# A change to a kernel

A Trainium2 kernel in raw Bass. Each change is traced through the code before it is run; then its result is given, and at the end why.

## The inputs

From the reference program:

~~~python
D_MODEL = 1024
BATCH = 1
SEQ = 1024
DEPTH = 1
DEC_BATCH = 1
DEC_SEQ = 32
PAST_LEN = 512
CHUNK = 64
D_MIX = D_MODEL
CONV_W = D_MIX // 2
CONV_GROUPS = 8
CONV_GROUP_DIM = CONV_W // CONV_GROUPS
CONV_K = 3
M_HEADS = 4
M_DV = (D_MIX - CONV_W) // M_HEADS
M_DK = M_DV // 2
D_FF = ((8 * D_MODEL // 3 + 127) // 128) * 128
N_IN = 3 * CONV_W + 2 * M_HEADS * M_DK + 2 * M_HEADS * M_DV + 2 * M_HEADS
EPS = 1e-6
kernel_name = 'hybrid_conv_mlstm_macaron_stream_step'
_drawn_inputs = setup_inputs
def setup_inputs(seed: int = 0) -> dict:
    key = jax.random.key(seed)
    ks = jax.random.split(key, 32)
    nrm = lambda k, shape, s: jax.random.normal(k, shape, jnp.float32) * s
    gain = lambda k, shape: 1.0 + 0.05 * jax.random.normal(k, shape, jnp.float32)
    b_f = jnp.linspace(3.0, 6.0, M_HEADS, dtype=jnp.float32)[None, :] + nrm(ks[13], (DEPTH, M_HEADS), 0.1)
    return {
        'x_prompt': nrm(ks[0], (BATCH, SEQ, D_MODEL), 1.0),
        'x_sample': nrm(ks[1], (DEC_BATCH, DEC_SEQ, D_MODEL), 1.0),
        'cache_conv': nrm(ks[2], (DEPTH, DEC_BATCH, CONV_K - 1, CONV_W), 1.0),
        'state_C': nrm(ks[3], (DEPTH, DEC_BATCH, M_HEADS, M_DK, M_DV), 0.1),
        'state_n': jnp.abs(nrm(ks[4], (DEPTH, DEC_BATCH, M_HEADS, M_DK), 0.5)),
        'state_m': nrm(ks[5], (DEPTH, DEC_BATCH, M_HEADS), 0.5),
        'ffn1_norm': gain(ks[6], (DEPTH, D_MODEL)),
        'ffn1_w_gate': nrm(ks[7], (DEPTH, D_MODEL, D_FF), D_MODEL ** -0.5),
        'ffn1_w_up': nrm(ks[8], (DEPTH, D_MODEL, D_FF), D_MODEL ** -0.5),
        'ffn1_w_down': nrm(ks[9], (DEPTH, D_FF, D_MODEL), D_FF ** -0.5),
        'mix_norm': gain(ks[10], (DEPTH, D_MODEL)),
        'w_in': nrm(ks[11], (DEPTH, D_MODEL, N_IN), D_MODEL ** -0.5),
        'b_igate': nrm(ks[12], (DEPTH, M_HEADS), 0.1),
        'b_fgate': b_f,
        'conv_w': nrm(ks[14], (DEPTH, CONV_K, CONV_W), 0.5),
        'conv_b': nrm(ks[15], (DEPTH, CONV_W), 0.01),
        'g_conv': gain(ks[16], (DEPTH, CONV_GROUPS, CONV_GROUP_DIM)),
        'g_mlstm': gain(ks[17], (DEPTH, M_HEADS, M_DV)),
        'w_out': nrm(ks[18], (DEPTH, D_MIX, D_MODEL), D_MIX ** -0.5),
        'ffn2_norm': gain(ks[19], (DEPTH, D_MODEL)),
        'ffn2_w_gate': nrm(ks[20], (DEPTH, D_MODEL, D_FF), D_MODEL ** -0.5),
        'ffn2_w_up': nrm(ks[21], (DEPTH, D_MODEL, D_FF), D_MODEL ** -0.5),
        'ffn2_w_down': nrm(ks[22], (DEPTH, D_FF, D_MODEL), D_FF ** -0.5),
        'final_norm': gain(ks[23], (D_MODEL,)),
    }
def setup_inputs(seed=0):
    import zlib
    import numpy as np
    out = dict(_drawn_inputs(seed))
    spreads = {}
    factors = {'state_C': 3.776, 'state_m': 3.798, 'conv_b': 7.932, 'g_mlstm': 3.979, 'ffn2_norm': 3.574}
    for name, (base, spread) in spreads.items():
        noise = np.random.default_rng([zlib.crc32(name.encode()), seed]).standard_normal(out[name].shape)
        drawn = base * np.exp(spread * noise) if base else spread * noise
        out[name] = __import__('jax').numpy.asarray(drawn.astype(out[name].dtype))
    for name, factor in factors.items():
        out[name] = (out[name] * factor).astype(out[name].dtype)
    return out
~~~

## The kernel

This version passes the check below. Parts that the changes do not touch are left out, as marked.

~~~python
import numpy as np
import concourse.bass as bass
from concourse import mybir
from contextlib import ExitStack
FP32 = mybir.dt.float32
FP32R = mybir.dt.float32r
BF16 = mybir.dt.bfloat16
ALU = mybir.AluOpType
ACT = mybir.ActivationFunctionType
D_MODEL = 1024
SEQ = 1024
DEC_SEQ = 32
TOKENS = SEQ + DEC_SEQ
P = 128
KT = D_MODEL // P
D_FF = ((8 * D_MODEL // 3 + 127) // 128) * 128
FT = D_FF // P
BLOCKS = 3
BLK = TOKENS // BLOCKS
CONV_W = D_MODEL // 2
CT = CONV_W // P
HEADS = 4
PAIRS = HEADS // 2
DV = (D_MODEL - CONV_W) // HEADS
DK = DV // 2
CHUNK = 128
CHUNKS = SEQ // CHUNK
EPS = 1e-6
N_IN = 3 * CONV_W + 2 * HEADS * DK + 2 * HEADS * DV + 2 * HEADS
COL_Q = 3 * CONV_W
COL_GATES = N_IN - 2 * HEADS
# ... lines 32 to 38 stand in the diff
    pass
def norm_semaphores(sh):
    sh.squared = sh.sem("squared")
    sh.square_added = sh.sem("square_added")
    sh.stats_done = sh.sem("stats_done")
    sh.root_step = sh.sem("root_step")
    sh.reciprocal_ready = sh.sem("reciprocal_ready")
    sh.root_ready = sh.sem("root_ready")
    sh.scaled = sh.sem("scaled")
    sh.norm_high = sh.sem("norm_high")
    sh.norm_low = sh.sem("norm_low")
def norm_buffers(sb):
    norm = Shared()
    norm.square = sb("square", [P, 2, BLK], FP32)
    norm.square_sum = sb("square_sum", [P, BLK], FP32)
    norm.mean_square = sb("mean_square", [P, BLK], FP32)
    norm.root_work = sb("root_work", [P, BLK], FP32)
    norm.inv_rms = sb("inv_rms", [P, BLK], FP32)
# ... lines 57 to 63 stand in the diff
                   ACT.Square).then_inc(sh.squared, 1)
def norm_squares(act, sh, n, ready, before):
# ... lines 66 to 68 left out
def norm_act_squaring(act, sh, n, ready, before):
    def square(k):
        act.wait_ge(ready, before + k + 1)
        norm_square(act, sh, n + 1, k)
    norm_root_act(act, sh, n)
    if n < NORM_FINAL:
        norm_split_act(act, sh, n, square)
    else:
# ... lines 77 to 86 stand in the diff
        if k:
            pool.tensor_tensor(sh.norm.square_sum[:, :], sh.norm.square_sum[:, :], sh.norm.square[:, i % 2, :],
                               ALU.add).then_inc(sh.square_added, 1)
# ... lines 90 to 97 stand in the diff
    mean, root, work = sh.norm.mean_square[:, :], sh.norm.inv_rms[:, :], sh.norm.root_work[:, :]
    dve.wait_ge(sh.stats_done, n + 1)
    if n >= 1:
        dve.wait_ge(sh.scaled, KT * n)
        dve.wait_ge(sh.root_step, 4 * n)
    dve.tensor_scalar(mean, bank[:, 0:BLK], EPS, None, ALU.add).then_inc(sh.root_step, 1)
    dve.wait_ge(sh.root_step, 4 * n + 1)
    dve.reciprocal(work, mean).then_inc(sh.reciprocal_ready, 1)
    dve.wait_ge(sh.root_ready, n + 1)
# ... lines 107 to 131 left out
def norm_split_act(act, sh, n, also=None):
# ... lines 133 to 144 left out
def norm_dve(dve, sh, n, bank, gain):
    norm_root_dve(dve, sh, n, bank)
    if n >= NORM_FINAL:
        norm_scale(dve, sh, n, gain)
    else:
        norm_split_dve(dve, sh, n, gain)
def norm_act(act, sh, n, also=None):
    norm_root_act(act, sh, n)
    if n < NORM_FINAL:
        norm_split_act(act, sh, n, also)
def products(pe, out, w_hi, w_lo, in_hi, in_lo, first=True, last=True, low_ready=None):
    pe.matmul(out, w_hi, in_hi, start=first, stop=False)
    if low_ready is not None:
        pe.matmul(out, w_lo, in_hi, start=False, stop=False)
        pe.wait_ge(*low_ready)
        return pe.matmul(out, w_hi, in_lo, start=False, stop=last)
    pe.matmul(out, w_hi, in_lo, start=False, stop=False)
    return pe.matmul(out, w_lo, in_hi, start=False, stop=last)
# ... lines 163 to 174 stand in the diff
    f.view = {"gate": w_gate.rearrange("(k p) n -> p k n", p=P), "up": w_up.rearrange("(k p) n -> p k n", p=P),
              "down": w_down.rearrange("(f p) n -> p f n", p=P)}
    f.loaded = {w: [sh.sem(f"{name}_{w}_loaded{j}") for j in range(2)] for w in KINDS}
    f.high = {w: sh.sem(f"{name}_{w}_high") for w in KINDS}
    f.low = {w: sh.sem(f"{name}_{w}_low") for w in KINDS}
    return f
def weight_load(sp, sh, f, w, tile, j):
    dst = sh.raw[SLOT[w, j]]
    if w == "down":
        src = f.view[w][:, bass.ds(tile, 1), :].rearrange("p f n -> p (f n)")
        sp.dma_start(dst, src).then_inc(f.loaded[w][j], 16)
    else:
        sp.dma_start(dst.rearrange("p (k n) -> p k n", n=P),
                     f.view[w][:, :, bass.ds(tile * P, P)]).then_inc(f.loaded[w][j], 16)
def weight_high(act, sh, f, w, j, pair):
    act.wait_ge(f.loaded[w][j], pair * 16 + 16)
    act.activation(sh.w_hi[SLOT[w, j]], sh.raw[SLOT[w, j]], ACT.Copy).then_inc(f.high[w], 1)
def weight_low(dve, sh, f, w, j, pair):
    dve.wait_ge(f.high[w], pair * 2 + j + 1)
    dve.tensor_tensor(sh.w_lo[SLOT[w, j]], sh.raw[SLOT[w, j]], sh.w_hi[SLOT[w, j]].bitcast(FP32),
                      ALU.subtract).then_inc(f.low[w], 1)
# ... lines 196 to 202 stand in the diff
        s = Shared()
        s.gate_done = sh.sem(f"{name}_gate_done")
        s.up_done = sh.sem(f"{name}_up_done")
        s.silu_ready = sh.sem(f"{name}_silu_ready")
        s.hidden_ready = sh.sem(f"{name}_hidden_ready")
# ... lines 208 to 210 left out
        s.x_added = sh.sem(f"{name}_x_added")
        sh.x_added = s.x_added
        block = sh.block
# ... lines 214 to 221 left out
        def _(sp):
            with sp.Fori(1, PAIRS_F) as pair:
                for w, j in FIRST_TILES:
                    sp.wait_ge(f.low[w], pair * 2 + (j - 1))
                    weight_load(sp, sh, f, w, pair * 2 + j, j)
            if following:
                following.loads(sp)
        @block.gpsimd
        def _(pool):
            if following:
                following.clears(pool)
            for b in range(BLOCKS):
# ... lines 234 to 245 stand in the diff
                act.activation(h_hi[:, j, :], hidden[:, j, :], ACT.Copy).then_inc(s.hidden_high, 1)
            def body(pair, first, last):
                for b in range(BLOCKS):
# ... lines 249 to 255 left out
                        weight_high(act, sh, f, "down", 1, pair)
                    if last and b == 1:
# ... lines 258 to 268 stand in the diff
                        weight_high(act, sh, f, "up", 0, pair + 1)
# ... lines 270 to 276 stand in the diff
                following.late_high(act)
            norm_squares(act, sh, out_norm + 2, s.x_added, (ROUNDS - 1) * 8)
            norm_act(act, sh, out_norm + 1)
        @block.vector
        def _(dve):
            def hidden_of(r, j):
                step = r * 2 + j
                dve.wait_ge(s.silu_ready, step + 1)
                dve.wait_ge(s.up_done, step + 1)
                if not (isinstance(r, int) and r == 0):
                    dve.wait_ge(s.hidden_low, step - 1)
                dve.tensor_tensor(hidden[:, j, :], silu[:, j, :], up_bank[j][:, 0:BLK], ALU.mult
                                  ).then_inc(s.hidden_ready, 1)
# ... lines 290 to 299 stand in the diff
                                             ).then_inc(s.x_added, 1)
            def body(pair, first, last):
                for b in range(BLOCKS):
                    r = pair * 3 + b
                    if b == 0 and not first:
                        weight_low(dve, sh, f, "gate", 1, pair)
                        weight_low(dve, sh, f, "up", 1, pair)
                        weight_low(dve, sh, f, "down", 0, pair)
# ... lines 308 to 317 stand in the diff
                        weight_low(dve, sh, f, "up", 0, pair + 1)
                    if following and last and b == 2:
# ... lines 320 to 327 left out
        def _(pe):
            def gate_up(pair, r, b, j, first, last):
                step = r * 2 + j
# ... lines 331 to 358 stand in the diff
                                    sh.w_lo[SLOT["down", j]][:, col], h_hi[:, j, :], h_lo[:, j, :], j == 0, j == 1,
                                    low_ready)
                for j in range(2):
                    step = r * 2 + j
                    pe.wait_ge(s.hidden_high, step + 1)
# ... lines 364 to 534 stand in the diff
    out = sh.raw
    transposed = sh.sem("y_transposed")
    copied_dve = sh.sem("y_copied_dve")
    copied_act = sh.sem("y_copied_act")
    stored = [sh.sem(f"y_stored{i}") for i in range(4)]
    count = [P] * (SEQ // P) + [DEC_SEQ]
    by_act = range(2, 5)
    by_dve = [sum(u not in by_act for u in range(t + 1)) for t in range(TILES)]
    block = sh.block
    @block.scalar
    def _(act):
        for t, n in enumerate(count):
            if t == 2:
                norm_act(act, sh, NORM_FINAL + 2)
            act.wait_ge(transposed, t + 1)
            if t >= 4:
                act.wait_ge(stored[t % 4], 16 * (t // 4))
            if t in by_act:
                act.activation(out[t % 4][0:n, 0:512], pairs[t % 3][0][0:n, :], ACT.Copy)
            act.activation(out[t % 4][0:n, 512:1024], pairs[t % 3][1][0:n, :], ACT.Copy).then_inc(copied_act, 1)
    @block.vector
    def _(dve):
        for t, n in enumerate(count):
            if t == 2:
                norm_dve(dve, sh, NORM_FINAL + 2, sh.bank[7], V_FINAL)
            if t in by_act:
                continue
            dve.wait_ge(transposed, t + 1)
            if t >= 4:
                dve.wait_ge(stored[t % 4], 16 * (t // 4))
            dve.tensor_copy(out[t % 4][0:n, 0:512], pairs[t % 3][0][0:n, :]).then_inc(copied_dve, 1)
    @block.tensor
    def _(pe):
# ... lines 568 to 580 left out
    def _(sp):
        for t, n in enumerate(count):
            sp.wait_ge(copied_dve, by_dve[t])
            sp.wait_ge(copied_act, t + 1)
            dst = y_prompt[t * P:(t + 1) * P, :] if t < SEQ // P else y_sample
            sp.dma_start(dst, out[t % 4][0:n, :]).then_inc(stored[t % 4], 16)
        for i in range(4):
            sp.wait_ge(stored[i], 16 * ((TILES - 1 - i) // 4 + 1))
def shared_tensors(nc, ctx):
    def sb(n, shape, dt):
        return ctx.enter_context(nc.sbuf_tensor(n, shape, dt))
    sh = Shared()
    sh.sem = lambda name: ctx.enter_context(nc.semaphore(name))
    sh.bank = [ctx.enter_context(nc.psum_tensor(f"bank{i}", [P, 512], FP32)) for i in range(8)]
    sh.x = sb("x", [P, 12, TOKENS], FP32)
    sh.in_hi = sb("in_hi", [P, KT, TOKENS], FP32R)
    sh.in_lo = sb("in_lo", [P, KT, TOKENS], FP32R)
    sh.raw_first = sb("raw", [P, 3, D_MODEL], FP32)
    sh.w_hi_first = sb("w_hi", [P, 3, D_MODEL], FP32R)
    sh.w_lo_first = sb("w_lo", [P, 3, D_MODEL], FP32R)
    sh.raw, sh.w_hi, sh.w_lo = ([a[:, i, :] for i in range(3)]
                                for a in (sh.raw_first, sh.w_hi_first, sh.w_lo_first))
    sh.vectors = sb("vectors", [P, V_END], FP32)
    sh.ident = sb("ident", [P, P], FP32)
    sh.ident16 = sb("ident16", [P, P], BF16)
    sh.mask = sb("mask", [P, P], BF16)
    sh.mean_all = sb("mean_all", [P, P], FP32)
    sh.mean_group = sb("mean_group", [P, P], FP32)
    sh.head_row = sb("head_row", [HEADS, HEADS, P], FP32)
    sh.pair_rows = sb("pair_rows", [HEADS, PAIRS, P], FP32)
    sh.gate_bias = sb("gate_bias", [36, 1], FP32)
    sh.max_before = sb("max_before", [HEADS, GROUPS], FP32)
# ... lines 613 to 616 left out
    m.view = w_in.rearrange("(k p) n -> p k n", p=P)
# ... lines 618 to 670 left out
    o.view = w_out.rearrange("(k p) n -> p k n", p=P)
# ... lines 672 to 712 left out
    o.w_halves, o.load, o.w_high, o.w_low, o.mix_high_of, o.mix_low_of, o.add = (
        w_halves, load, w_high, w_low, mix_high, mix_low, add)
# ... lines 715 to 717 left out
PADDED = TOKENS + 4
# ... lines 719 to 729 left out
        def sb(n, shape, dt=FP32):
            return ctx.enter_context(nc.sbuf_tensor(f"mix_{n}", shape, dt))
        def sem(n):
            return sh.sem(f"mix_{n}")
        rows = sb("rows", [P, 5, PADDED])
# ... lines 735 to 793 left out
        s.mean_ready = sem("mean_ready")
# ... lines 795 to 817 left out
        block = sh.block
# ... lines 819 to 1471 left out
        sh.norm = next_norm
ROW_STEPS = 20
def out_phase(nc, sh, o, f):
    block = sh.block
    before = {("gate", 0): 2, ("up", 0): 0, ("gate", 1): 1, ("up", 1): 3, ("down", 0): 4, ("down", 1): 5}
    @block.sync
    def _(sp):
        sp.wait_ge(o.low, KT)
        for w, j in FIRST_TILES:
            weight_load(sp, sh, f, w, j, j)
    @block.gpsimd
    def _(pool):
        for b in range(BLOCKS):
            norm_add(pool, sh, NORM_FFN2 + b)
# ... lines 1486 to 1499 left out
    def _(dve):
# ... lines 1501 to 1521 left out
    def _(pe):
# ... lines 1523 to 1541 left out
def encoder_kernel(nc, args, outs):
    with ExitStack() as ctx:
        sh = shared_tensors(nc, ctx)
        sh.block = ctx.enter_context(nc.Block())
        def lines(name, pattern, **sizes):
            return args[name].rearrange(pattern, **sizes)
        vector_rows = [
# ... lines 1549 to 1553 left out
        def columns(ap):
            return ap.rearrange("(n a) -> n a", a=1)
        x_parked = nc.dram_tensor("x_parked", (P, KT, TOKENS), FP32, kind="Internal").ap()
        f1, f2 = (ffn_weights(sh, n, args[f"{n}_w_gate"], args[f"{n}_w_up"], args[f"{n}_w_down"])
                  for n in ("ffn1", "ffn2"))
# ... lines 1559 to 1567 stand in the diff
            with ExitStack() as hidden_ctx:
# ... lines 1569 to 1577 left out
            def more_buffers():
                return wide_buffers(sh, lambda n, shape, dt: mix_ctx.enter_context(nc.sbuf_tensor(f"ffn2_{n}", shape, dt)))
            mixer_phase(nc, sh, m, o, heads(args["state_C"]), head_columns(args["state_n"]), x_parked, conv_out,
                        conv_rows(outs["prompt_conv"]), heads(outs["prompt_C"]), head_columns(outs["prompt_n"]),
                        columns(outs["prompt_m"]),
# ... lines 1583 to 1589 stand in the diff
          "ffn1_w_up", "ffn1_w_down", "mix_norm", "w_in", "b_igate", "b_fgate", "conv_w", "conv_b", "g_conv",
# ... lines 1591 to 1596 left out
def kernel(**inputs):
# ... lines 1598 to 1601 left out
        for _ in range(ones):
            ap = ap[0]
        return ap
    arrays, args, outs = {}, {}, {}
# ... lines 1606 to 1610 left out
        args[name] = inner(ap, ones)
    for name, shape, ones in OUTPUTS:
        outs[name] = inner(nc.dram_tensor(f"out_{name}", shape, FP32, kind="ExternalOutput").ap(), ones)
# ... lines 1614 to 1616 left out
~~~

## The check

Each version is built for the chip and then run in the instruction-level simulator with its race detector on. The run must end, and the outputs must be finite and agree with the reference within bounds. A version can fail by a data race, a semaphore race, a deadlock, NaN or inf, wrong values, a read of memory that it has not written, or a refusal by the build. The simulator fills memory that was never written with NaN and refuses most reads of bytes that still belong to an earlier tile. The race detector takes semaphore waits and drains, with what follows from them, as order. Queue order serves between TensorE's matmuls and transposes, except in the row-tile case below; on another engine it does not order a compute instruction's write after an earlier compute instruction's read, whatever the distance. It also counts as data races, when nothing orders them, two engines on one PSUM bank and 32-partition quadrant, reads included; two matmuls from different row tiles of one tiling mode into one bank and quadrant; and two Pool instructions in which different Q7 cores both read or both write the same 16 partitions, the cores being counted from each operand's start partition. A wait on an engine's compute instruction covers its earlier compute instructions. Most reads of SBUF or PSUM bytes last written under another tensor's name are refused, padding included.

## Change 1, to the kernel above

~~~diff
--- before.py
+++ after.py
@@ -32,7 +32,7 @@
 NEG = -1e30
 V_FFN1, V_MIX, V_FFN2, V_FINAL, V_CONVW, V_CONVB, V_GCONV, V_GMLSTM, V_CACHE, V_END = (
     0, 8, 16, 24, 32, 44, 48, 52, 56, 64)
-NORM_FFN1, NORM_MIX, NORM_FFN2, NORM_FINAL = range(0, 4 * BLOCKS, BLOCKS)
+NORM_MIX, NORM_FFN2, NORM_FINAL = range(0, 3 * BLOCKS, BLOCKS)
 def block_columns(b):
     return slice(b * BLK, (b + 1) * BLK)
 class Shared:
@@ -57,7 +57,7 @@
     norm.normed = sb("normed", [P, 3, BLK], FP32)
     return norm
 def norm_square(act, sh, n, k):
-    i = (n - 1) * KT + k
+    i = n * KT + k
     if i >= 2:
         act.wait_ge(sh.square_added, i - 1)
     act.activation(sh.norm.square[:, i % 2, :], sh.x[:, k, block_columns(n % BLOCKS)],
@@ -77,10 +77,10 @@
         for k in range(KT):
             square(k)
 def norm_add(pool, sh, n):
-    if n >= 2:
+    if n:
         pool.wait_ge(sh.stats_done, n)
     for k in range(KT):
-        i = (n - 1) * KT + k
+        i = n * KT + k
         pool.wait_ge(sh.squared, i + 1)
         if i:
             pool.wait_ge(sh.square_added, i)
@@ -90,8 +90,9 @@
         else:
             pool.tensor_copy(sh.norm.square_sum[:, :], sh.norm.square[:, i % 2, :]).then_inc(sh.square_added, 1)
 def norm_stats(pe, sh, n, bank):
-    pe.wait_ge(sh.square_added, n * KT)
-    pe.wait_ge(sh.root_step, 4 * (n - 1) + 1)
+    pe.wait_ge(sh.square_added, (n + 1) * KT)
+    if n:
+        pe.wait_ge(sh.root_step, 4 * (n - 1) + 1)
     pe.matmul(bank[:, 0:BLK], sh.mean_all[:, :], sh.norm.square_sum[:, :],
               start=True, stop=True).then_inc(sh.stats_done, 1)
 def norm_root_dve(dve, sh, n, bank):
@@ -163,12 +164,17 @@
 KINDS = ("gate", "up", "down")
 SLOT = {("gate", 0): 0, ("up", 0): 1, ("gate", 1): 2, ("up", 1): 3, ("down", 0): 4, ("down", 1): 5}
 FIRST_TILES = (("gate", 0), ("up", 0), ("gate", 1), ("up", 1), ("down", 0), ("down", 1))
-def wide_buffers(sh, sb):
+def wide_buffers(sh, sb, over=lambda n, shape, dt: None):
+    sh.late_tokens = over("late_tokens", [P, 3, D_MODEL], FP32)
     norm = norm_buffers(sb)
-    for a, kind in ((sh.raw, "raw"), (sh.w_hi, "w_hi"), (sh.w_lo, "w_lo")):
-        more = sb(f"{kind}_more", [P, 3, D_MODEL], FP32 if kind == "raw" else FP32R)
+    raw, hi_up, lo_up = sb("raw_more", [P, 3, D_MODEL], FP32), sb("w_hi_up", [P, D_MODEL], FP32R), sb("w_lo_up", [P, D_MODEL], FP32R)
+    sh.early_tokens = over("early_tokens", [P, 4, D_MODEL], FP32)
+    down = sb("w_down", [P, 4, D_MODEL], FP32R)
+    for a, more in ((sh.raw, [raw[:, i, :] for i in range(3)]),
+                    (sh.w_hi, [hi_up[:, :], down[:, 0, :], down[:, 1, :]]),
+                    (sh.w_lo, [lo_up[:, :], down[:, 2, :], down[:, 3, :]])):
         del a[3:]
-        a.extend(more[:, i, :] for i in range(3))
+        a.extend(more)
     return norm
 def ffn_weights(sh, name, w_gate, w_up, w_down):
     f = Shared()
@@ -196,7 +202,7 @@
 def hidden_buffers(nc, name, ctx):
     return [ctx.enter_context(nc.sbuf_tensor(f"{name}_{n}", [P, 2, BLK], dt))
             for n, dt in (("silu", FP32), ("hidden", FP32), ("hidden_hi", FP32R), ("hidden_lo", FP32R))]
-def ffn_phase(nc, sh, name, f, own_norms, gain, out_norm, out_gain, following=None, hidden_tensors=None):
+def ffn_phase(nc, sh, name, f, own_norm, gain, out_norm, out_gain, following=None, hidden_tensors=None, head=None):
     with ExitStack() as ctx:
         silu, hidden, h_hi, h_lo = hidden_tensors or hidden_buffers(nc, name, ctx)
         gate_bank, up_bank, down_bank = sh.bank[0:2], sh.bank[2:4], sh.bank[4:8]
@@ -234,12 +240,14 @@
                 norm_add(pool, sh, out_norm + b)
         @block.scalar
         def _(act):
-            def hidden_of(r, j):
+            def hidden_act(r, j, middle=None):
                 step = r * 2 + j
                 act.wait_ge(s.gate_done, step + 1)
                 if not (isinstance(r, int) and r == 0):
                     act.wait_ge(s.hidden_ready, step - 1)
                 act.activation(silu[:, j, :], gate_bank[j][:, 0:BLK], ACT.Silu).then_inc(s.silu_ready, 1)
+                if middle is not None:
+                    middle()
                 act.wait_ge(s.hidden_ready, step + 1)
                 if not (isinstance(r, int) and r == 0):
                     act.wait_ge(s.down_done, r * 8)
@@ -258,11 +266,12 @@
                         norm_squares(act, sh, out_norm, s.x_added, (r - 1) * 8)
                     if last and b == 2:
                         norm_act_squaring(act, sh, out_norm, s.x_added, (r - 1) * 8)
-                    if first and b == 0 and len(own_norms) == 2:
-                        norm_act(act, sh, own_norms[0], lambda k: norm_square(act, sh, own_norms[1], k))
-                    if first and b == 1:
-                        norm_act(act, sh, own_norms[-1])
-                    hidden_of(r, 0)
+                    if first and b == 1 and own_norm is not None:
+                        norm_act(act, sh, own_norm)
+                    if first and b < 2 and head:
+                        head.act_round(act, b, lambda j, middle: hidden_act(r, j, middle))
+                        continue
+                    hidden_act(r, 0)
                     if b == 2 and not last:
                         act.wait_ge(s.up_done, r * 2 + 1)
                         weight_high(act, sh, f, "gate", 0, pair + 1)
@@ -270,7 +279,7 @@
                     if following and last and b == 2:
                         act.wait_ge(s.up_done, r * 2 + 1)
                         following.early_high(act)
-                    hidden_of(r, 1)
+                    hidden_act(r, 1)
             loop(act, body)
             if following:
                 act.wait_ge(s.up_done, ROUNDS * 2)
@@ -290,10 +299,10 @@
                 dve.wait_ge(s.hidden_high, step + 1)
                 dve.tensor_tensor(h_lo[:, j, :], hidden[:, j, :], h_hi[:, j, :].bitcast(FP32),
                                   ALU.subtract).then_inc(s.hidden_low, 1)
-            def add_down(r, b):
+            def add_down(r, b, ds=range(KT)):
                 if not (isinstance(r, int) and r < 3):
                     dve.wait_ge(s.x_added, r * 8 - 16)
-                for d in range(KT):
+                for d in ds:
                     dve.wait_ge(s.down_done, r * 8 + (d + 1))
                     dve.scalar_tensor_tensor(sh.x[:, d, block_columns(b)], down_bank[d % 4][:, 0:BLK], 0.5,
                                              sh.x[:, d, block_columns(b)], ALU.mult, ALU.add
@@ -308,10 +317,13 @@
                         weight_low(dve, sh, f, "down", 1, pair)
                     if last and b == 2:
                         norm_dve(dve, sh, out_norm, gate_bank[0], out_gain)
-                    if first and b == 0 and len(own_norms) == 2:
-                        norm_dve(dve, sh, own_norms[0], down_bank[3], gain)
-                    if first and b == 1:
-                        norm_dve(dve, sh, own_norms[-1], gate_bank[1], gain)
+                    if first and b == 1 and own_norm is not None:
+                        norm_dve(dve, sh, own_norm, gate_bank[1], gain)
+                    if first and b < 2 and head:
+                        head.dve_round(dve, b, lambda j: hidden_of(r, j), lambda ds: add_down(r, b, ds))
+                        continue
+                    if first and head:
+                        dve.wait_ge(head.raw_copied_act, TOKEN_TILES)
                     hidden_of(r, 0)
                     if b == 2 and not last:
                         weight_low(dve, sh, f, "gate", 0, pair + 1)
@@ -331,28 +343,29 @@
                 for w, bank, read in (("gate", gate_bank[j], s.silu_ready), ("up", up_bank[j], s.hidden_ready)):
                     if not (isinstance(r, int) and r == 0):
                         pe.wait_ge(read, step - 1)
-                    if first and len(own_norms) == 2 and (b, j, w) == (0, 0, "up"):
-                        for copied in sh.tokens_copied:
-                            pe.wait_ge(copied, SEQ // P + 1)
-                        norm_stats(pe, sh, own_norms[0], down_bank[3])
-                    if first and (b, j, w) == (1, 0, "gate"):
+                    if first and own_norm is not None and (b, j, w) == (1, 0, "gate"):
                         pe.wait_ge(s.silu_ready, 2)
-                        norm_stats(pe, sh, own_norms[-1], gate_bank[1])
-                    if first and (b, j, w) == (1, 1, "gate"):
-                        pe.wait_ge(sh.root_step, own_norms[-1] * 4 + 1)
+                        norm_stats(pe, sh, own_norm, gate_bank[1])
+                    if first and own_norm is not None and (b, j, w) == (1, 1, "gate"):
+                        pe.wait_ge(sh.root_step, own_norm * 4 + 1)
                     if last and b == 2 and j == 0 and w == "gate":
                         pe.wait_ge(sh.root_step, out_norm * 4 + 1)
                     if b == 0:
                         pe.wait_ge(f.low[w], pair * 2 + (j + 1))
                     for k in range(KT):
                         if first and j == 0 and w == "gate":
-                            pe.wait_ge(sh.norm_low, (own_norms[-1] - 2 + b) * KT + k + 1)
+                            if head:
+                                pe.wait_ge(head.normed_low, 2 * BLOCK_LAST_TILE[b] + k // 4 + 1)
+                            else:
+                                pe.wait_ge(sh.norm_low, (own_norm - 2 + b) * KT + k + 1)
                         col = slice(k * P, (k + 1) * P)
                         done = products(pe, bank[:, 0:BLK], sh.w_hi[SLOT[w, j]][:, col], sh.w_lo[SLOT[w, j]][:, col],
                                         sh.in_hi[:, k, block_columns(b)], sh.in_lo[:, k, block_columns(b)],
                                         k == 0, k == KT - 1)
                     done.then_inc(s.gate_done if w == "gate" else s.up_done, 1)
-            def down(pair, r, b):
+                    if first and head:
+                        head.pe_after(pe, w, b, j, s)
+            def down(pair, r, b, first):
                 def half(d, j, low_ready=None):
                     col = slice(d * P, (d + 1) * P)
                     return products(pe, down_bank[d % 4][:, 0:BLK], sh.w_hi[SLOT["down", j]][:, col],
@@ -364,171 +377,314 @@
                     if b == 0:
                         pe.wait_ge(f.low["down"], pair * 2 + (j + 1))
                     for d in range(4):
+                        if j == 0 and first and head and b < 2:
+                            head.pe_bank_free(pe, b, d)
                         if j == 0 and not (isinstance(r, int) and r == 0):
                             pe.wait_ge(s.x_added, r * 8 + (d - 3))
                         done = half(d, j, (s.hidden_low, step + 1) if d == 0 else None)
                         if j == 1:
                             done.then_inc(s.down_done, 1)
                 for d in range(4, KT):
+                    if first and head and d in (4, 6):
+                        head.pe_in_down(pe, b, d, s)
                     pe.wait_ge(s.x_added, r * 8 + (d - 3))
                     half(d, 0)
                     half(d, 1).then_inc(s.down_done, 1)
+                if first and head:
+                    head.pe_in_down(pe, b, KT, s)
             def body(pair, first, last):
                 for b in range(BLOCKS):
                     r = pair * 3 + b
                     gate_up(pair, r, b, 0, first, last)
                     gate_up(pair, r, b, 1, first, last)
-                    if first and b == 0:
-                        pe.wait_ge(sh.root_step, (own_norms[-1] - 1) * 4 + 1)
+                    if first and b == 0 and own_norm is not None:
+                        pe.wait_ge(sh.root_step, (own_norm - 1) * 4 + 1)
                     if last and b:
                         pe.wait_ge(s.silu_ready, r * 2 + 1)
                         norm_stats(pe, sh, out_norm + b - 1, gate_bank[0])
-                    down(pair, r, b)
+                    down(pair, r, b, first)
             loop(pe, body)
-def load_phase(nc, sh, x_prompt, x_sample, vector_rows, f):
+TOKEN_TILES = SEQ // P + 1
+TILE_TOKENS = [P] * (SEQ // P) + [DEC_SEQ]
+BLOCK_LAST_TILE = [((b + 1) * BLK - 1) // P for b in range(BLOCKS)]
+def head_phase(nc, sh, x_prompt, x_sample, vector_rows, gain_row, f, early_tokens, late_tokens):
     with ExitStack() as ctx:
-        tokens = ctx.enter_context(nc.sbuf_tensor("tokens", [P, 3, D_MODEL], FP32))
+        turned_in = ctx.enter_context(nc.sbuf_tensor("first_normed", [P, 3, D_MODEL], FP32))
         rows = ctx.enter_context(nc.sbuf_tensor("vector_rows", [V_END, P], FP32))
-        pairs = [(sh.bank[a], sh.bank[b]) for a, b in ((4, 5), (6, 7), (1, 3))]
-        vec_bank, stats_bank = sh.bank[2], sh.bank[0]
-        const = sh.sem("const")
-        vec_in = sh.sem("vec_in")
-        vec_t = sh.sem("vec_t")
-        vec_out = sh.sem("vec_out")
-        buffers = [*(tokens[:, i, :] for i in range(3)), *sh.raw[2:6]]
-        TURN = len(buffers)
-        tok_in = [sh.sem(f"tok_in{i}") for i in range(TURN)]
-        first_squared = sh.sem("first_squared")
-        transposed = sh.sem("tokens_transposed")
-        copied_dve = sh.sem("tokens_copied_dve")
-        copied_act = sh.sem("tokens_copied_act")
-        sh.tokens_copied = (copied_dve, copied_act)
-        block = sh.block
-        TILES = SEQ // P + 1
-        count = [P] * (SEQ // P) + [DEC_SEQ]
-        def first_square(k):
-            return sh.x[:, KT + k % 4, block_columns(k // 4)]
-        @block.sync
-        def _(sp):
-            for view, first in vector_rows:
-                sp.dma_start(rows[first:first + view.shape[0], :], view).then_inc(vec_in, 16)
-            for t, n in enumerate(count):
-                if t >= TURN:
-                    sp.wait_ge(transposed, t - TURN + 1)
-                src = x_prompt[t * P:(t + 1) * P, :] if t < SEQ // P else x_sample
-                sp.dma_start(buffers[t % TURN][0:n, :], src).then_inc(tok_in[t % TURN], 16)
-                if t == 2:
-                    for w, j in FIRST_TILES[:2]:
-                        weight_load(sp, sh, f, w, j, j)
-            for i, (w, j) in enumerate(FIRST_TILES[2:]):
-                sp.wait_ge(transposed, 3 + i + 1)
-                weight_load(sp, sh, f, w, j, j)
-        @block.gpsimd
-        def _(pool):
-            n = 0
-            for tile, value in ((sh.ident, 0.0), (sh.mask, 0.0), (sh.ident16, 0.0), (sh.head_row, 0.0),
-                                (sh.pair_rows, 0.0), (sh.mean_all, 1.0 / D_MODEL), (sh.mean_group, 0.0)):
-                pool.memset(tile[:], value).then_inc(const, 1)
-                n += 1
-                pool.wait_ge(const, n)
-            for m in (sh.ident, sh.ident16):
-                pool.affine_select(out=m[:, :], in_=m[:, :], compare_op=ALU.not_equal, fill=1.0, base=0,
-                                   pattern=[[-1, P]], channel_multiplier=1).then_inc(const, 1)
-            pool.affine_select(out=sh.mask[:, :], in_=sh.mask[:, :], compare_op=ALU.is_ge, fill=NEG,
-                               base=0, pattern=[[1, P]], channel_multiplier=-1).then_inc(const, 1)
-            pool.affine_select(out=sh.head_row[:], in_=sh.head_row[:], compare_op=ALU.not_equal,
-                               fill=-1.0, base=0, pattern=[[1, HEADS], [0, P]], channel_multiplier=-1
-                               ).then_inc(const, 1)
-            pool.affine_select(out=sh.pair_rows[:].rearrange("r p (e d) -> r p e d", e=2),
-                               in_=sh.pair_rows[:].rearrange("r p (e d) -> r p e d", e=2),
-                               compare_op=ALU.not_equal, fill=DK ** -0.5, base=0,
-                               pattern=[[2, PAIRS], [1, 2], [0, DK]], channel_multiplier=-1
-                               ).then_inc(const, 1)
-            pool.wait_ge(const, n + 5)
-            for e in range(2):
-                g = slice(e * DK, (e + 1) * DK)
-                pool.memset(sh.mean_group[g, g], 1.0 / DK).then_inc(const, 1)
-                n += 1
-                pool.wait_ge(const, n + 5)
-            for b in range(1, BLOCKS):
-                norm_add(pool, sh, b)
-        @block.tensor
-        def _(pe):
-            def tile(t):
-                n = count[t]
-                pe.wait_ge(tok_in[t % TURN], 16 * (t // TURN) + 16)
-                if t >= 3:
-                    pe.wait_ge(copied_dve, t - 2)
-                    pe.wait_ge(copied_act, t - 2)
-                for k in range(KT):
-                    last = pe.transpose(pairs[t % 3][k // 4][:, (k % 4) * P:(k % 4) * P + n],
-                                        buffers[t % TURN][0:n, k * P:(k + 1) * P], sh.ident[0:n, 0:n])
-                last.then_inc(transposed, 1)
-            pe.wait_ge(const, 14)
-            pe.wait_ge(vec_in, 16 * len(vector_rows))
-            pe.transpose(vec_bank[:, 0:V_END], rows[:, :], sh.ident[0:V_END, 0:V_END]).then_inc(vec_t, 1)
-            for t in range(3):
-                tile(t)
-            for k in range(KT):
-                pe.wait_ge(first_squared, k + 1)
-                last = pe.matmul(stats_bank[:, 0:BLK], sh.mean_all[:, :], first_square(k),
-                                 start=k == 0, stop=k == KT - 1)
-            last.then_inc(sh.stats_done, 1)
-            for t in range(3, TILES):
-                tile(t)
+        sums = ctx.enter_context(nc.sbuf_tensor("token_sums", [P, 2 * TOKEN_TILES], FP32))
+        minus_half = ctx.enter_context(nc.sbuf_tensor("minus_half", [P, 1], FP32))
+    h = Shared()
+    const = sh.sem("const")
+    gain_in = sh.sem("gain_in")
+    tok_in = [sh.sem(f"tok_in{i}") for i in range(TOKEN_TILES)]
+    vec_in = sh.sem("vec_in")
+    vec_t = sh.sem("vec_t")
+    vec_out = sh.sem("vec_out")
+    squares_summed = sh.sem("squares_summed")
+    mean_ready = sh.sem("token_mean_ready")
+    root_ready = sh.sem("token_root_ready")
+    normed = sh.sem("tokens_normed")
+    normed_turned = sh.sem("normed_turned")
+    normed_high = sh.sem("normed_high")
+    h.normed_low = normed_low = sh.sem("normed_low")
+    raw_turned = sh.sem("raw_turned")
+    h.raw_copied_act = raw_copied_act = sh.sem("raw_copied_act")
+    raw_copied_dve = sh.sem("raw_copied_dve")
+    h.raw_turned = raw_turned
+    tokens = [*(early_tokens[:, i, :] for i in range(3)), *(sh.x[:, KT + i, 0:D_MODEL] for i in range(4)),
+              *(late_tokens[:, i, :] for i in range(2))]
+    junk, gain = early_tokens[:, 3, :], late_tokens[:, 2, :]
+    out = [*(turned_in[:, i, :] for i in range(3)), *tokens[3:]]
+    bank = sh.bank
+    normed_banks = [(bank[a], bank[b]) for a, b in
+                    ((4, 5), (6, 7), (1, 3), (0, 2), (1, 3), (0, 2), (0, 2), (1, 3), (0, 2))]
+    raw_banks = [(bank[4 + 2 * i], bank[5 + 2 * i]) for i in (0, 1, 0, 1, 0, 1, 0, 1, 0)]
+    vec_bank = bank[6]
+    block = sh.block
+    def columns(t):
+        return slice(t * P, t * P + TILE_TOKENS[t])
+    def turned(banks, half, t):
+        return banks[half][:, :].rearrange("p (k n) -> p k n", n=P)[:, :, 0:TILE_TOKENS[t]]
+    def turn(pe, banks, source, t, signal):
+        n = TILE_TOKENS[t]
+        for k in range(KT):
+            last = pe.transpose(banks[k // 4][:, (k % 4) * P:(k % 4) * P + n], source[0:n, k * P:(k + 1) * P],
+                                sh.ident[0:n, 0:n])
+        last.then_inc(signal, 1)
+    def turn_normed(pe, t):
+        pe.wait_ge(normed, t + 1)
+        turn(pe, normed_banks[t], out[t], t, normed_turned)
+    def turn_raw(pe, t):
+        turn(pe, raw_banks[t], tokens[t], t, raw_turned)
+    @block.sync
+    def _(sp):
+        def token(t):
+            src = x_prompt[t * P:(t + 1) * P, :] if t < SEQ // P else x_sample
+            sp.dma_start(tokens[t][0:TILE_TOKENS[t], :], src).then_inc(tok_in[t], 16)
+        for t in range(3):
+            token(t)
+        for w, j in FIRST_TILES[:2]:
+            weight_load(sp, sh, f, w, j, j)
+        for t in range(3, 6):
+            token(t)
+        for w, j in FIRST_TILES[2:]:
+            weight_load(sp, sh, f, w, j, j)
+        for t in range(6, TOKEN_TILES):
+            token(t)
+        for view, first in vector_rows:
+            sp.dma_start(rows[first:first + view.shape[0], :], view).then_inc(vec_in, 16)
+    @block.gpsimd
+    def _(pool):
+        pool.memset(sh.ident[:], 0.0).then_inc(const, 1)
+        pool.memset(minus_half[:, :], -0.5).then_inc(const, 1)
+        pool.wait_ge(const, 2)
+        pool.affine_select(out=sh.ident[:, :], in_=sh.ident[:, :], compare_op=ALU.not_equal, fill=1.0, base=0,
+                           pattern=[[-1, P]], channel_multiplier=1).then_inc(const, 1)
+        n = 3
+        for tile, value in ((sh.mask, 0.0), (sh.ident16, 0.0), (sh.head_row, 0.0),
+                            (sh.pair_rows, 0.0), (sh.mean_all, 1.0 / D_MODEL), (sh.mean_group, 0.0)):
+            pool.memset(tile[:], value).then_inc(const, 1)
+            n += 1
+        for t in range(TOKEN_TILES):
+            pool.wait_ge(squares_summed, t + 1)
+            part = slice(0, TILE_TOKENS[t])
+            mean, root = sums[part, t:t + 1], sums[part, TOKEN_TILES + t:TOKEN_TILES + t + 1]
+            pool.tensor_scalar(mean, mean, EPS, None, ALU.add).then_inc(mean_ready, 1)
+            pool.wait_ge(mean_ready, t + 1)
+            pool.tensor_tensor(root, mean, minus_half[part, :], ALU.pow).then_inc(root_ready, 1)
+        pool.wait_ge(const, n)
+        pool.affine_select(out=sh.ident16[:, :], in_=sh.ident16[:, :], compare_op=ALU.not_equal, fill=1.0, base=0,
+                           pattern=[[-1, P]], channel_multiplier=1).then_inc(const, 1)
+        pool.affine_select(out=sh.mask[:, :], in_=sh.mask[:, :], compare_op=ALU.is_ge, fill=NEG,
+                           base=0, pattern=[[1, P]], channel_multiplier=-1).then_inc(const, 1)
+        pool.affine_select(out=sh.head_row[:], in_=sh.head_row[:], compare_op=ALU.not_equal,
+                           fill=-1.0, base=0, pattern=[[1, HEADS], [0, P]], channel_multiplier=-1
+                           ).then_inc(const, 1)
+        pool.affine_select(out=sh.pair_rows[:].rearrange("r p (e d) -> r p e d", e=2),
+                           in_=sh.pair_rows[:].rearrange("r p (e d) -> r p e d", e=2),
+                           compare_op=ALU.not_equal, fill=DK ** -0.5, base=0,
+                           pattern=[[2, PAIRS], [1, 2], [0, DK]], channel_multiplier=-1
+                           ).then_inc(const, 1)
+        for e in range(2):
+            g = slice(e * DK, (e + 1) * DK)
+            pool.memset(sh.mean_group[g, g], 1.0 / DK).then_inc(const, 1)
+    CONSTANTS = 15
+    @block.tensor
+    def _(pe):
+        pe.wait_ge(const, 3)
+        for t in range(3):
+            turn_normed(pe, t)
+    def pe_after(pe, w, b, j, s):
+        if b == 0:
+            if (w, j) == ("gate", 0):
+                pe.wait_ge(normed_low, 2)
+                turn_raw(pe, 0)
+            elif (w, j) == ("up", 0):
+                pe.wait_ge(normed_low, 4)
+                turn_raw(pe, 1)
+                pe.wait_ge(raw_copied_act, 1)
+                pe.wait_ge(raw_copied_dve, 1)
+                turn_raw(pe, 2)
+            elif (w, j) == ("gate", 1):
+                for t in (3, 4):
+                    pe.wait_ge(tok_in[t], 16)
+                    pe.wait_ge(raw_copied_act, t - 1)
+                    pe.wait_ge(raw_copied_dve, t - 1)
+                    turn_raw(pe, t)
+            else:
+                pe.wait_ge(tok_in[5], 16)
+                pe.wait_ge(raw_copied_act, 4)
+                pe.wait_ge(raw_copied_dve, 4)
+                turn_raw(pe, 5)
+        elif b == 1:
+            if (w, j) == ("gate", 0):
+                pe.wait_ge(tok_in[6], 16)
+                pe.wait_ge(s.x_added, 6)
+                turn_raw(pe, 6)
+            elif (w, j) == ("up", 0):
+                pe.wait_ge(tok_in[7], 16)
+                pe.wait_ge(s.x_added, 8)
+                turn_raw(pe, 7)
+                pe.wait_ge(tok_in[8], 16)
+                pe.wait_ge(raw_copied_act, 7)
+                pe.wait_ge(raw_copied_dve, 7)
+                turn_raw(pe, 8)
+            elif (w, j) == ("up", 1):
+                pe.wait_ge(const, CONSTANTS)
+                pe.wait_ge(vec_in, 16 * len(vector_rows))
+                pe.wait_ge(raw_copied_act, 8)
+                pe.wait_ge(raw_copied_dve, 8)
+                pe.transpose(vec_bank[:, 0:V_END], rows[:, :], sh.ident[0:V_END, 0:V_END]).then_inc(vec_t, 1)
+    def pe_bank_free(pe, b, d):
+        if d in (0, 2):
+            copied = (5, 6)[d // 2] if b == 0 else (9, 8)[d // 2]
+            pe.wait_ge(raw_copied_act, copied)
+            pe.wait_ge(raw_copied_dve, copied)
+        if b == 1 and d == 2:
             pe.wait_ge(vec_out, 1)
-            pe.wait_ge(sh.root_step, 1)
-        @block.vector
-        def _(dve):
-            def tile(t):
-                dve.wait_ge(transposed, t + 1)
-                dve.tensor_copy(sh.x[:, 0:4, t * P:t * P + count[t]],
-                                pairs[t % 3][0][:, :].rearrange("p (k n) -> p k n", n=P)[:, :, 0:count[t]]
-                                ).then_inc(copied_dve, 1)
+    def pe_in_down(pe, b, d, s):
+        if b == 2:
+            return
+        t = 3 * b + {4: 3, 6: 4, KT: 5}[d]
+        pe.wait_ge(s.hidden_ready, 2 * b + (2 if d == 6 else 1))
+        if d == KT:
+            pe.wait_ge(normed_low, 2 * t - 2)
+        turn_normed(pe, t)
+    def norm_tile(dve, t):
+        n = TILE_TOKENS[t]
+        dve.wait_ge(root_ready, t + 1)
+        if t == 0:
+            dve.wait_ge(gain_in, 16)
+        if t >= 3:
+            dve.wait_ge(raw_turned, t + 1)
+        dve.scalar_tensor_tensor(out[t][0:n, :], tokens[t][0:n, :], sums[0:n, TOKEN_TILES + t:TOKEN_TILES + t + 1],
+                                 gain[0:n, :], ALU.mult, ALU.mult).then_inc(normed, 1)
+    def low_tile(dve, t):
+        for half in range(2):
+            dve.wait_ge(normed_high, 2 * t + half + 1)
+            k = slice(4 * half, 4 * half + 4)
+            dve.tensor_tensor(sh.in_lo[:, k, columns(t)], turned(normed_banks[t], half, t),
+                              sh.in_hi[:, k, columns(t)].bitcast(FP32), ALU.subtract).then_inc(normed_low, 1)
+    def raw_dve(dve, t):
+        dve.wait_ge(raw_turned, t + 1)
+        dve.tensor_copy(sh.x[:, 0:4, columns(t)], turned(raw_banks[t], 0, t)).then_inc(raw_copied_dve, 1)
+    @block.vector
+    def _(dve):
+        norm_tile(dve, 0)
+        norm_tile(dve, 1)
+        low_tile(dve, 0)
+        norm_tile(dve, 2)
+        weight_low(dve, sh, f, "gate", 0, 0)
+        low_tile(dve, 1)
+        weight_low(dve, sh, f, "up", 0, 0)
+        low_tile(dve, 2)
+        weight_low(dve, sh, f, "gate", 1, 0)
+        weight_low(dve, sh, f, "up", 1, 0)
+    def dve_round(dve, b, hidden, add_down):
+        t = 3 * b + 3
+        raw_dve(dve, t - 3 if b == 0 else 6)
+        hidden(0)
+        if b == 0:
+            raw_dve(dve, 1)
+            raw_dve(dve, 2)
+            weight_low(dve, sh, f, "down", 0, 0)
+            weight_low(dve, sh, f, "down", 1, 0)
+            raw_dve(dve, 3)
+            raw_dve(dve, 4)
+            hidden(1)
+            raw_dve(dve, 5)
+            for i in range(3):
+                norm_tile(dve, t + i)
+        else:
+            raw_dve(dve, 7)
+            raw_dve(dve, 8)
+            for i in range(3):
+                norm_tile(dve, t + i)
+            hidden(1)
             dve.wait_ge(vec_t, 1)
             dve.tensor_copy(sh.vectors[:, :], vec_bank[:, 0:V_END]).then_inc(vec_out, 1)
-            for t in range(3):
-                tile(t)
-            weight_low(dve, sh, f, "gate", 0, 0)
-            weight_low(dve, sh, f, "up", 0, 0)
-            for t in range(3, 6):
-                tile(t)
-            dve.wait_ge(vec_out, 1)
-            norm_dve(dve, sh, 0, stats_bank, V_FFN1)
-            for t in range(6, TILES):
-                tile(t)
-            weight_low(dve, sh, f, "gate", 1, 0)
-            weight_low(dve, sh, f, "up", 1, 0)
-            weight_low(dve, sh, f, "down", 0, 0)
-            weight_low(dve, sh, f, "down", 1, 0)
-        @block.scalar
-        def _(act):
-            def tile(t):
-                act.wait_ge(transposed, t + 1)
-                act.activation(sh.x[:, 4:8, t * P:t * P + count[t]],
-                               pairs[t % 3][1][:, :].rearrange("p (k n) -> p k n", n=P)[:, :, 0:count[t]],
-                               ACT.Copy).then_inc(copied_act, 1)
-            for t in range(3):
-                tile(t)
-            act.wait_ge(copied_dve, 3)
-            act.wait_ge(copied_act, 3)
-            for k in range(KT):
-                act.activation(first_square(k), sh.x[:, k, block_columns(0)], ACT.Square).then_inc(first_squared, 1)
-            weight_high(act, sh, f, "gate", 0, 0)
-            weight_high(act, sh, f, "up", 0, 0)
-            for t in range(3, 6):
-                tile(t)
-            act.wait_ge(copied_dve, 6)
-            act.wait_ge(copied_act, 6)
-            norm_act(act, sh, 0, lambda k: norm_square(act, sh, 1, k))
-            for t in range(6, TILES):
-                tile(t)
-            weight_high(act, sh, f, "gate", 1, 0)
-            weight_high(act, sh, f, "up", 1, 0)
+        dve.wait_ge(raw_copied_act, t)
+        add_down(range(4))
+        low_tile(dve, t)
+        add_down(range(4, 6))
+        low_tile(dve, t + 1)
+        add_down(range(6, KT))
+        low_tile(dve, t + 2)
+    def square(act, t):
+        n = TILE_TOKENS[t]
+        act.wait_ge(tok_in[t], 16)
+        if t:
+            act.wait_ge(squares_summed, t)
+        act.activation(junk[0:n, :], tokens[t][0:n, :], ACT.Square, scale=D_MODEL ** -0.5,
+                       accum_out=sums[0:n, t:t + 1]).then_inc(squares_summed, 1)
+    def high_tile(act, t):
+        act.wait_ge(normed_turned, t + 1)
+        for half in range(2):
+            k = slice(4 * half, 4 * half + 4)
+            act.activation(sh.in_hi[:, k, columns(t)], turned(normed_banks[t], half, t), ACT.Copy
+                           ).then_inc(normed_high, 1)
+    def raw_act(act, t):
+        act.wait_ge(raw_turned, t + 1)
+        act.activation(sh.x[:, 4:8, columns(t)], turned(raw_banks[t], 1, t), ACT.Copy).then_inc(raw_copied_act, 1)
+    @block.scalar
+    def _(act):
+        act.dma_start(gain, gain_row).then_inc(gain_in, 16)
+        for t in range(3):
+            square(act, t)
+        high_tile(act, 0)
+        weight_high(act, sh, f, "gate", 0, 0)
+        high_tile(act, 1)
+        weight_high(act, sh, f, "up", 0, 0)
+        high_tile(act, 2)
+        weight_high(act, sh, f, "gate", 1, 0)
+        weight_high(act, sh, f, "up", 1, 0)
+        for t in range(3, 6):
+            square(act, t)
+    def act_round(act, b, hidden):
+        if b == 0:
+            hidden(0, lambda: raw_act(act, 0))
+            raw_act(act, 1)
+            raw_act(act, 2)
+            act.wait_ge(raw_turned, 3)
             weight_high(act, sh, f, "down", 0, 0)
             weight_high(act, sh, f, "down", 1, 0)
-            act.wait_ge(copied_dve, TILES)
-            act.wait_ge(copied_act, TILES)
+            def middle():
+                raw_act(act, 3)
+                raw_act(act, 4)
+            hidden(1, middle)
+            raw_act(act, 5)
+            for t in range(6, TOKEN_TILES):
+                square(act, t)
+        else:
+            hidden(0, lambda: raw_act(act, 6))
+            raw_act(act, 7)
+            raw_act(act, 8)
+            hidden(1, None)
+        for t in range(3 * b + 3, 3 * b + 6):
+            high_tile(act, t)
+    h.pe_after, h.pe_bank_free, h.pe_in_down, h.dve_round, h.act_round = (
+        pe_after, pe_bank_free, pe_in_down, dve_round, act_round)
+    return h
 def final_phase(nc, sh, y_prompt, y_sample):
     TILES = SEQ // P + 1
     pairs = [sh.bank[0:2], sh.bank[2:4], sh.bank[4:6]]
@@ -1559,9 +1715,16 @@
         m = mixer_weights(sh, args["w_in"], columns(args["b_igate"]), columns(args["b_fgate"]),
                           columns(args["state_m"]), x_parked, f1)
         with ExitStack() as ffn_ctx:
-            sh.norm = wide_buffers(sh, lambda n, shape, dt: ffn_ctx.enter_context(nc.sbuf_tensor(f"ffn1_{n}", shape, dt)))
-            load_phase(nc, sh, args["x_prompt"], args["x_sample"], vector_rows, f1)
-            ffn_phase(nc, sh, "ffn1", f1, (NORM_FFN1 + 1, NORM_FFN1 + 2), V_FFN1, NORM_MIX, V_MIX, m)
+            def over(n, shape, dt):
+                with nc.sbuf_tensor(f"ffn1_{n}", shape, dt) as lent:
+                    pass
+                return lent
+            sh.norm = wide_buffers(sh, lambda n, shape, dt: ffn_ctx.enter_context(nc.sbuf_tensor(f"ffn1_{n}", shape, dt)),
+                                   over)
+            gain_row = args["ffn1_norm"].unsqueeze(0).to_broadcast([P, D_MODEL])
+            head = head_phase(nc, sh, args["x_prompt"], args["x_sample"], vector_rows, gain_row, f1,
+                              sh.early_tokens, sh.late_tokens)
+            ffn_phase(nc, sh, "ffn1", f1, None, None, NORM_MIX, V_MIX, m, head=head)
         with ExitStack() as mix_ctx:
             with nc.sbuf_tensor("conv_out", [P, CT, TOKENS], FP32) as conv_out:
                 pass
@@ -1583,7 +1746,7 @@
                         conv_rows(outs["sample_conv"]), heads(outs["sample_C"]), head_columns(outs["sample_n"]),
                         columns(outs["sample_m"]), more_buffers)
             out_phase(nc, sh, o, f2)
-            ffn_phase(nc, sh, "ffn2", f2, (NORM_FFN2 + 2,), V_FFN2, NORM_FINAL, V_FINAL,
+            ffn_phase(nc, sh, "ffn2", f2, NORM_FFN2 + 2, V_FFN2, NORM_FINAL, V_FINAL,
                       hidden_tensors=hidden2)
         final_phase(nc, sh, outs["y_prompt"], outs["y_sample"])
 INPUTS = ["x_prompt", "x_sample", "cache_conv", "state_C", "state_n", "state_m", "ffn1_norm", "ffn1_w_gate",
~~~

### Trace

1. The diff, in order.
- The norm numbering drops FFN1. `norm_square`, `norm_add` and `norm_stats` move to an index from 0.
- `wide_buffers` lends `late_tokens` [P,3,1024] under the norm buffers and `early_tokens` [P,4,1024] under `down`. It also rebuilds slots 3 to 5 of `w_hi` and `w_lo`.
- `ffn_phase` takes `own_norm` and `head`. ACT, DVE and PE gain head hooks in rounds 0 and 1, and `add_down` takes a range.
- `load_phase` becomes `head_phase`. It has token-wise norms, banks 0 to 7, `turned_in`, `rows`, `sums`, `minus_half` and new semaphores.
- `encoder_kernel` gains `over` and `gain_row` and makes new calls.

2. Norm numbering. For n=0, `i = n * KT + k` runs 0 to 7, and `norm_add` with n=0 skips `stats_done`. `norm_stats` waits `square_added >= 8` and has no `root_step` wait. `norm_root_dve` computes `4 * n + 1` = 1 for n=0. For n=1, stats waits root_step 1, which `4 * (n - 1) + 1` gives. These counts agree with each other.

3. Space of the lent tensors. `late_tokens` is 3*4096 = 12288 bytes. The printed norm buffers are 2816 + 4*1408 + 4224 = 12672 bytes, so it fits under them. Their first use is at NORM_MIX in the last pair, after tokens 7 and 8 and the gain have been consumed. `square` and the sums are written before they are read. `early_tokens` is 16384 bytes, and `down` [P,4,1024] is 16384 bytes from the same start, since `over` leaves its context before `down` is allocated. The match is slot for slot: early 0 is w_hi[4], early 1 is w_hi[5], early 2 is w_lo[4] and early 3 is w_lo[5].

4. `turned_in` is released before the hidden buffers are allocated. These take 4*2816 = 11264 bytes, inside the 12288 of `turned_in`, so `rows`, `sums` and `minus_half` behind it are untouched by them. The first silu write waits `gate_done >= 1`, and PE turned tiles 0 to 2 before that matmul. The overlap is ordered.

5. Startup. ACT squares tiles 0 to 2 after `tok_in[t]`. Pool waits `squares_summed`, adds EPS, waits `mean_ready`, then computes pow. DVE waits `root_ready`, and `gain_in` for t=0. PE waits const 3; only the three ident and minus_half instructions come first, but could a later memset fill that count? Pool's memsets follow the select on its own queue, and a core takes its share in order; the completion join covers the earlier instruction. Tiles 0 to 2 turn into (4,5), (6,7) and (1,3). Block 0 uses columns 0 to 351, held by tiles 0 to 2, and PE waits normed_low 5 then 6. Bank 1 is next written by gate j=1, after both halves of tile 2 were read.

6. Raw turns in round 0. Tile 0 goes to (4,5) after normed_low 2. Tile 1 goes to (6,7) after 4, and tile 2 to (4,5) after copied 1. Tiles 3 and 4 wait for 2 and 3 copies, and tile 5 waits for 4. Down d=0 waits for 5 copies, which frees banks 4 and 5. d=2 waits for 6 copies, which frees 6 and 7. The banks are ordered.

7. Is there a cycle in round 0's down? PE at d=4 waits normed 4. DVE runs `raw_dve(5)`, then `norm_tile(3..5)`, whose roots need squares 3 to 5, issued before the rounds. At KT, PE waits normed_low 8. DVE reaches `low_tile(3)` after `add_down(range(4))`, whose down_done 1 to 4 need no later turn. ACT reaches `high_tile(3)` after squares 6 to 8, which need only `tok_in`, and the sync queue has no waits in the head. No cycle appears there.

8. Who overwrites the early tokens? `act.wait_ge(raw_turned, 3)` precedes `weight_high(... "down", 0, 0)`, so PE has finished with early 0 to 2. DVE's reads in `norm_tile(0..2)` precede `normed`, on which PE waited. DVE's `weight_low("down", 0/1)` waits f.high, which follows ACT's squares 3 to 5. Their junk writes are therefore ordered before w_lo[5] is written.

9. Does the junk end there? `junk = early_tokens[:, 3, :]` is w_lo[5] by step 3. In round 0 ACT issues, in order, `weight_high` of down 0 and 1, `hidden(1, middle)`, `raw_act(act, 5)`, and then `for t in range(6, TOKEN_TILES): square(act, t)`. Each of these writes `junk[0:n, :]`. DVE wrote w_lo[5] before `hidden(1)`, and ACT waited hidden_ready 2, so the first junk write lands after the weight low part is in place. It replaces that part with squares of tokens: 128 partitions for t=6 and 7, and 32 for t=8.

10. Is PE's read of w_lo[5] ordered with that write? `half(d, 1)` in round 0 reads `sh.w_lo[SLOT["down", j]]` with j=1. PE waits hidden_high 2, f.low["down"] 2, raw copies 5 and 6, and hidden_low 2. All of these are raised before ACT's square 6. `square` waits only `tok_in[t]` and `squares_summed`, neither of which PE raises after these reads. Nothing orders the two in either direction: ACT's write and PE's read of the same 4 KiB are concurrent. Raw copy 6 starts both at nearly the same moment.

11. Consequences further on. Rounds 1 and 2 of pair 0 read w_lo[5] again, since down 1 is reloaded only for pair 1. By then its last writer is `early_tokens` under another name, and the values are squares rather than a rounding remainder. That would be refused, or would give wrong values, if the run got so far.

12. The remaining places, briefly. `norm_tile` in place for t>=3 waits `raw_turned >= t+1`, and the square was read before the root. The vector transpose into bank 6 waits 8 copies, and round 1's d=2 waits `vec_out`. Tile 6 in round 1 waits x_added 6, which covers the reads of banks 4 and 5. The left-out lines do not bear on `junk`.

13. Weighing. The unordered overlap of `square(act, 6)` on `junk` with PE's `half(d, 1)` in round 0 exists on every schedule. The read under another tensor's name is certain from round 1 but in round 0 depends on timing. The forecast is a data race on w_lo[5], with the refused read as second candidate and wrong values behind both.

Verdict before the run: it fails with a data race (chance of passing: 4 in 100).

### Result

The version read memory that it had not written, or went out of bounds.

~~~text
RuntimeError: Attempt to read data for sbuf tensor ffn1_w_down (id: 33) accessed memory that's potentially conflicting with
  - ffn1_early_tokens (line 1719, 
~~~

## Trying a fix

Step 9 found it: `ffn1_w_down` (id 33) holds `w_lo[5]`, while `ffn1_early_tokens` (line 1719, message cut there) holds `junk`, written by squares 6 to 8. They must precede the down highs, on which `weight_low` waits; that needs no new buffer.

~~~diff
--- before.py
+++ after.py
@@ -508,4 +508,5 @@
         for e in range(2):
             g = slice(e * DK, (e + 1) * DK)
+            pool.wait_ge(const, n + 4 + e)
             pool.memset(sh.mean_group[g, g], 1.0 / DK).then_inc(const, 1)
     CONSTANTS = 15
@@ -666,4 +667,6 @@
             raw_act(act, 1)
             raw_act(act, 2)
+            for t in range(6, TOKEN_TILES):
+                square(act, t)
             act.wait_ge(raw_turned, 3)
             weight_high(act, sh, f, "down", 0, 0)
@@ -674,6 +677,4 @@
             hidden(1, middle)
             raw_act(act, 5)
-            for t in range(6, TOKEN_TILES):
-                square(act, t)
         else:
             hidden(0, lambda: raw_act(act, 6))
~~~

All junk writes now precede `f.high["down"]` 2, so `w_lo[5]` stays under its own name. The moved squares wait only on unblocked DMAs, so no cycle arises. A second fault could hide: the `mean_group` memset at partition 64 uses cores 0 to 3 where the unawaited selects use 4 to 7. Waits for 13 and 14 order it; `CONSTANTS` stays 15. Left-out mixer lines remain the chief risk. Chance of passing: 80 in 100.

The patched version passed the check.

The pass confirms that the early squares end the refused read; the patched version was not run on a chip. The move cures the fault. The down highs now stand behind the loads and squares of tiles 6 to 8, so the down weights can no longer be prepared before those tiles have arrived. "must precede" is too strong: other scratch bytes would also do. "wait only on unblocked DMAs" is false: `square` also waits on `squares_summed`. The Pool wait was not tested alone. The printed code shows no other place to mend.

## Why change 1 failed

The check's rule decides: most reads of bytes last written under another tensor's name are refused, and this one was. In the load phase before the change no tokens or scratch lay in the bytes of `w_hi` or `w_lo`: the low parts of slots 3 to 5 lay in their own `w_lo_more`, and the tokens were loaded into `tokens` and into raw slots 2 to 5, under those tensors' own names.

The round 1 read follows the squares on every schedule, because ACT raises that round's `hidden_high` after them. A chip would be harmed too (not run): the code makes PE multiply by token squares instead of the rounding remainder.

The trace in hindsight. Step 13 went wrong, not the search. Steps 3, 9 and 11 reached the exact bytes, writer and reader, and step 11 said that such a read "would be refused".

Step 13 then ranked the round 0 overlap of `square(act, 6)` with `half(d, 1)` above it, assuming without proof that an unordered pair is reported before a read of foreign bytes. The printed code shows that nothing orders the round 0 pair and that the round 1 read under the wrong name occurs on every schedule; it does not show which of the two is reported first. Step 11's "if the run got so far" treated the race as a stop that had already happened. Whether the race detector would also have flagged round 0 is not shown.

Step 7 is loose as well: squares 6 to 8 wait on `squares_summed` besides `tok_in`, and in the failing version they sit behind `raw_act(act, 5)`, which waits on PE's `raw_turned`. No cycle follows from that. Step 10 says that all of PE's waits are raised before square 6. That is not guaranteed: DVE raises `hidden_low` 2 and its sixth raw copy, and ACT waits for neither before that square. The pair stays unordered all the same.

The trace also passed over a Pool hazard, which the first try's forecast names: by the check's rule, the `mean_group` memset with e = 1 conflicts with the selects on `ident16` and `mask`. The patched version orders them. Whether the check would have reported the pair is not shown.

In the patched version both readings are closed: every write to `junk` comes before `w_lo[5]` gets its weights, so neither round's read meets squares.

To carry over. When a scratch output is placed in bytes lent to a later tensor, list every write to the scratch and check that none falls between a write of the new owner and a read that needs it. If one does, and the read is ordered after it with no rewrite between, that read, if it is of the kinds that the check refuses (most are), is refused on every schedule that reaches it, whether or not a race is found too.
